# A change to a kernel

A Trainium2 kernel in raw Bass. Each change is traced through the code before it is run; then its result is given, and at the end why.

## The inputs

From the reference program:

~~~python
D_MODEL = 1024
BATCH = 1
SEQ = 256
DEPTH = 2
N_MIXERS = 2
NORM_EPS = 1e-6
GDN_K_HEADS = 8
GDN_V_HEADS = 16
GDN_HEAD_K = 128
GDN_HEAD_V = 128
GDN_CONV = 4
GDN_CHUNK = 64
GDN_QK = GDN_K_HEADS * GDN_HEAD_K
GDN_V = GDN_V_HEADS * GDN_HEAD_V
GDN_CONV_DIM = 2 * GDN_QK + GDN_V
GDN_PROJ = GDN_CONV_DIM + GDN_V + 2 * GDN_V_HEADS
SC_WIDTH = 2 * D_MODEL
SC_CONV = 3
SC_PROJ = 4 * SC_WIDTH
N_GDN_LAYERS = (DEPTH + 1) // 2
N_SC_LAYERS = DEPTH // 2
DEPTH_2 = 1
RET_HEADS = D_MODEL // 256
RET_QK_DIM = D_MODEL
RET_V_DIM = 2 * D_MODEL
RET_HEAD_QK = RET_QK_DIM // RET_HEADS
RET_HEAD_V = RET_V_DIM // RET_HEADS
RET_CHUNK = 128
ROPE_BASE = 10000.0
GN_EPS = 1e-5
CONV_DIM = D_MODEL
CONV_WIDTH = 31
LN_EPS = 1e-5
RMS_EPS = 1e-6
IN_SPLITS = (RET_QK_DIM, RET_QK_DIM, RET_V_DIM, RET_V_DIM, CONV_DIM, CONV_DIM, CONV_DIM, D_MODEL, D_MODEL)
IN_WIDTH = sum(IN_SPLITS)
_drawn_inputs = setup_inputs
def setup_inputs(seed=0):
    out = dict(first_inputs(seed))
    for name, value in second_inputs(seed + 1).items():
        if name != "x":
            out[name + "_2"] = value
    return out
def setup_inputs(seed=0):
    import zlib
    import numpy as np
    out = dict(_drawn_inputs(seed))
    spreads = {}
    factors = {'b_ada_2': 4.65,
     'pre_norm_g_2': 8.0,
     'conv_b_2': 23.637,
     'conv_ln_g_2': 8.0,
     'conv_ln_b_2': 42.948,
     'post_norm_g_2': 8.0}
    for name, (base, spread) in spreads.items():
        noise = np.random.default_rng([zlib.crc32(name.encode()), seed]).standard_normal(out[name].shape)
        drawn = base * np.exp(spread * noise) if base else spread * noise
        out[name] = __import__('jax').numpy.asarray(drawn.astype(out[name].dtype))
    for name, factor in factors.items():
        out[name] = (out[name] * factor).astype(out[name].dtype)
    return out
~~~

## The kernel

This version passes the check below. Parts that the changes do not touch are left out, as marked.

~~~python
import math
from contextlib import ExitStack
import numpy as np
import concourse.bass as bass
from concourse import mybir
F32 = mybir.dt.float32
F32R = mybir.dt.float32r
I32 = mybir.dt.int32
ACT = mybir.ActivationFunctionType
ALU = mybir.AluOpType
AX_X = mybir.AxisListType.X
P = 128
SEQ = 256
NT = SEQ // P
D = 1024
KT = D // P
KH2 = KT // 2
# ... lines 18 to 43 left out
CC = 256
# ... lines 45 to 51 left out
FIRST_BANK = {"conv_out": 2, "w_out": 2}
OUT_PIECES = 2
HANDED = [name for before, name in zip(ORDER, ORDER[1:]) if READ_BY[name] != READ_BY[before]]
FIRST = {}
# ... lines 56 to 62 left out
assert COUNT["sc_in"] == 4 * KT
# ... lines 64 to 69 left out
def build(nc, x_in, pre_norm_w, post_norm_w, gdn_w_in, gdn_conv_w, gdn_A_log, gdn_dt_bias, gdn_norm_w, gdn_w_out,
# ... lines 71 to 73 left out
    with ctx:
        def sem(name):
            return ctx.enter_context(nc.semaphore(name))
# ... lines 77 to 79 left out
        def at(name, offset, shape, dt=F32):
            return nc.alloc_sbuf_tensor_at(name, shape, dt, offset=offset)
# ... lines 82 to 89 left out
                n *= s
            return at(name, room(n), shape, dt)
        K = 1024
        o_raw = top[0]
        raw = [new(f"w_raw{s}", [P, KT, CC]) for s in range(RING)]
        w_hi = [new(f"w_hi{s}", [P, KH2, CC], F32R) for s in range(4)]
# ... lines 96 to 102 stand in the diff
        const = new("const", [P, C_LOW + 1, P])
        ident, ones = const[:, C_ID, :], const[:, C_ONE, :]
        o_row = room(4 * K)
        row = at("row", o_row, [P, D])
        nw_col = new("nw_col", [P, 1])
        par = new("par", [P, 4, P])
# ... lines 109 to 124 left out
        xn = at("xn", o_ar, [P, NT, D])
        hx = at("hx", o_ar + 8 * K, [P, KT, SEQ])
        junk = at("junk", o_ar + 8 * K, [P, NT, D])
        vecs = at("vecs", o_ada + 4 * K, [P, 4, P])
        qkvT = at("qkvT", o_ar, [P, 4 * KT, SEQ])
        zo = at("zo", o_ar + 32 * K, [P, NT, GV])
        PT = at("PT", o_ar + 48 * K, [P, NT, VH, P])
        cacc = [at(f"cacc{s}", o_yT + (24 + 2 * s) * K, [P, 2, SEQ]) for s in range(2)]
        sq = [at(f"sq{s}", o_yT + (28 + 2 * s) * K, [P, 2, SEQ]) for s in range(2)]
        ba_raw = at("ba_raw", o_ar + 32 * K, [P, KT, P])
        ba_hi = at("ba_hi", o_ar + 36 * K, [P, KT, P], F32R)
        ba_lo = at("ba_lo", o_ar + 40 * K, [P, KT, P], F32R)
        gz, gl, gs = (at(f"gate{s}", o_ar + (44 + s) * K, [P, SEQ]) for s in range(3))
# ... lines 138 to 143 left out
        S = [qkvT[:, 0:VH, 0:P], S1[:, :, :]]
# ... lines 145 to 151 left out
        kdec, R, U, V, s1 = (at(n, o_hT + 2 * s * K, [P, HG, P]) for s, n in enumerate(("kdec", "R", "U", "V", "s1")))
        qS = [at(f"qS{q}", o_hT + (10 + 2 * q) * K, [P, HG, P]) for q in range(2)]
        osq = [at("osq0", o_hT + 14 * K, [P, HG, P]), at("osq1", o_ada + 4 * K, [P, HG, P])]
        sc_u = at("sc_u", o_ar + 16 * K, [P, 2, SEQ])
        sc_cu = at("sc_cu", o_ar + 18 * K, [P, 2, SEQ])
        sc_v = at("sc_v", o_ar + 20 * K, [P, 2, SEQ])
# ... lines 158 to 163 stand in the diff
        qkT = at("qkT", o_q, [P, 2 * KT, SEQ])
        vt = at("vt", o_q + 16 * K, [P, NT, 2 * D])
        o_t = o_q + 32 * K
        st = at("st", o_t, [P, RH, 3 * P])
        glu, rp1, rp2 = (at(n, o_t + 2 * s * K, [P, 2, SEQ]) for s, n in enumerate(("glu", "rp1", "rp2")))
        lnm = at("lnm", o_t + 7 * K, [P, 2, SEQ])
        cT_hi, cT_lo = at("cT_hi", o_ar, [P, KT, SEQ], F32R), at("cT_lo", o_q + 24 * K, [P, KT, SEQ], F32R)
# ... lines 171 to 177 left out
        pos_i = at("pos_i", o_ar + 28 * K, [P, SEQ], I32)
        ang, turn = at("ang", o_ar + 29 * K, [P, SEQ]), at("turn", o_ar + 30 * K, [P, 2, SEQ])
        gdiag = at("gdiag", o_q, [P, KT, P])
        ln_sum = [at(f"ln_sum{s}", o_t + (9 + 2 * s) * K, [P, 2, SEQ]) for s in range(2)]
        psum = ctx.enter_context(nc.psum_tensor("psum", [P, 8, 512], F32))
        def bank(b, inner=SEQ):
            return psum[:, b, :].rearrange("p (a n) -> p a n", n=inner)
        raw_ready = [sem(f"raw_ready{s}") for s in range(RING)]
        hi_ready, lo_ready = sem("hi_ready"), sem("lo_ready")
        half_done = sem("half_done")
        bank_free = sem("bank_free")
# ... lines 189 to 191 left out
        vecs_loaded, small_loaded, ba_loaded, rope_loaded = (
            sem(n) for n in ("vecs_loaded", "small_loaded", "ba_loaded", "rope_loaded"))
# ... lines 194 to 226 left out
            sem(n) for n in ("w6_done", "z6_ready", "s6_done", "s6_ready"))
        kdec_ready, u_done, u_ready, o0_done, s1_done, s1_ready = (
            sem(n) for n in ("kdec_ready", "u_done", "u_ready", "o0_done", "s1_done", "s1_ready"))
        ks_done, r_ready, qs_ready, vn_done, vn_ready, o1_done = (
            sem(n) for n in ("ks_done", "r_ready", "qs_ready", "vn_done", "vn_ready", "o1_done"))
        oa_ready, ob_ready, osqa_ready, osqb_ready, o_var = (
# ... lines 233 to 240 stand in the diff
        rp_step = sem("rp_step")
        sco_done, st_ready, ro_done, gn_step, gn_ready = (
            sem(n) for n in ("sco_done", "st_ready", "ro_done", "gn_step", "gn_ready"))
        rg_ready = sem("rg_ready")
        ln_sum_step = sem("ln_sum_step")
# ... lines 246 to 277 left out
        def _(sp):
# ... lines 279 to 282 left out
            def chunk(g, slot, src, wait=True):
                if wait:
                    sp.wait_ge(lo_ready, g * 2 - 2 * (RING - 1))
                o = raw[slot][:, :, :] if src.shape[-1] == CC else wide(raw[slot])
                sp.dma_start(o, src).then_inc(raw_ready[slot], 16)
            def phase(name, where, with_ada=False, start=0, of=cols):
                g0 = FIRST[name]
# ... lines 290 to 411 left out
            for t in range(NT):
                for q in range(OUT_PIECES):
                    c = slice(q * D // OUT_PIECES, (q + 1) * D // OUT_PIECES)
# ... lines 415 to 419 left out
        def _(pe):
            def product(o, l_hi, l_lo, r_hi, r_lo, start, stop):
                pe.matmul(o, l_hi, r_hi, start=start, stop=False, skip_group_check=True)
                pe.matmul(o, l_hi, r_lo, start=False, stop=False, skip_group_check=True)
                return pe.matmul(o, l_lo, r_hi, start=False, stop=stop, skip_group_check=True)
            def chunk(i, g0, j, b, a_hi, a_lo, k0, channels, part, operand=None):
                o = bank(b)
                if part is None:
                    pe.wait_ge(bank_free, i * 4 + (g0 + j + 1))
                elif part == 0:
                    pe.wait_ge(bank_free, i * 4 + (g0 + j + 2))
                for h in range(2):
                    s = j % 2 * 2 + h
                    pe.wait_ge(lo_ready, i * 8 + (2 * (g0 + j) + h + 1))
                    for m in range(2):
                        mine = slice(m * P, (m + 1) * P)
                        for k in range(KH2):
                            ka = k0 + h * KH2 + k
                            if operand is not None and m == 0 and k % 2 == 0:
                                ready, before = operand
                                pe.wait_ge(ready, before + (h * KH2 + k) // 2 + 1)
                            first = m == 0 and h == 0 and k == 0 and part != 1
                            last = h == 1 and k == KH2 - 1 and part != 0
                            if channels:
                                mm = product(o[:, m, :], w_hi[s][:, k, mine], w_lo[s][:, k, mine], a_hi[:, ka, :], a_lo[:, ka, :], first, last)
# ... lines 445 to 450 stand in the diff
                    ka = k + 2 * h + e
                    mm = product(psum[:, b + m, :], a_hi[:, ka, mine], a_lo[:, ka, mine], wide(w_hi[s])[:, e, :], wide(w_lo[s])[:, e, :],
                                 start and h == 0 and e == 0, stop and h == 1 and e == 1)
                return mm
            def wide_half(g, h, b, a_hi, a_lo, k, start, stop, operand=None):
                if operand is not None:
                    pe.wait_ge(operand[0], operand[1] + k // 2 + h + 1)
                pe.wait_ge(lo_ready, 2 * g + h + 1)
                for m in range(NT):
                    mm = wide_piece(g, h, m, b, a_hi, a_lo, k, start, stop)
                mm.then_inc(half_done, 1)
            def wide_last(g, b, a_hi, a_lo, k, operand=None):
                for m in range(NT):
                    for h in range(2):
                        if m == 0:
                            if operand is not None:
                                pe.wait_ge(operand[0], operand[1] + k // 2 + h + 1)
                            pe.wait_ge(lo_ready, 2 * g + h + 1)
                        mm = wide_piece(g, h, m, b, a_hi, a_lo, k, False, True)
                        if m:
                            mm.then_inc(half_done, 1)
                        elif h:
                            mm.then_inc(first_done, 1)
            def wide_phase(name, a_hi, a_lo, operand=None, beside=None, upto=None):
                g0 = FIRST[name]
                for c in range(upto or COUNT[name]):
                    g = g0 + c
                    if c % 2 == 0:
                        pe.wait_ge(bank_free, g + 2)
                    if name == ORDER[-1] and c == COUNT[name] - 1:
                        wide_last(g, (FIRST_BANK[name] + c - 1) % 4, hT_hi, hT_lo, KH2)
                        return
                    b = 4 if name == "z" and c >= Z_AHEAD - 1 else (FIRST_BANK.get(name, 0) + c - c % 2) % 4
                    for h in range(2):
                        wide_half(g, h, b, a_hi, a_lo, c % 2 * KH2, c % 2 == 0, c % 2 == 1, operand if c < 2 else None)
                    if beside is not None:
                        beside(c)
            def wide_deep(name, a_hi, a_lo, operand, start=0):
                g0 = FIRST[name]
                for c in range(start, COUNT[name]):
                    if c % 4 == 0:
                        pe.wait_ge(bank_free, g0 + c // 2 + 2)
                    if c == COUNT[name] - 1:
                        wide_last(g0 + c, c // 4 * 2, a_hi, a_lo, c % 4 * KH2)
                        return
                    for h in range(2):
                        wide_half(g0 + c, h, c // 4 * 2, a_hi, a_lo, c % 4 * KH2, c % 4 == 0, c % 4 == 3, operand if c < 4 else None)
            def phase(name, a_hi, a_lo, channels, deep=False, operand=None, beside=None, loop_beside=None):
                g0 = FIRST[name]
                if name in HANDED and ORDER[ORDER.index(name) - 1] in DEEP:
                    pe.wait_ge(bank_free, 4 + g0)
                if deep:
# ... lines 503 to 509 stand in the diff
                        if beside is not None:
                            beside(4 * i + j)
                        if i_beside is not None:
                            loop_beside(i_beside, j)
                if beside is not None:
                    for i in range(COUNT[name] // 4):
                        step(i)
                elif loop_beside is not None:
# ... lines 518 to 527 left out
            def pre_norm(n, fill=(0, 0)):
                for t in range(NT):
                    keep_clock(fill[t])
                    for k in range(KT):
                        if k % KH2 == 0:
                            pe.wait_ge(xn_ready, (NT * n + t) * 2 + k // KH2 + 1)
# ... lines 534 to 538 left out
            pe.transpose(psum[:, 7, 0:2 * KT], vecs[0:2 * KT, 1, :], ident[0:2 * KT, 0:2 * KT]).then_inc(small_turned, 1)
            pe.wait_ge(taps_loaded, 16)
            pe.transpose(psum[:, 3, 0:P], vecs[:, 0, :], ident).then_inc(small_turned, 1)
            pre_norm(0)
            def squares(n):
                pe.wait_ge(sq_ready, n + 1)
                for m in range(2):
                    for t in range(NT):
                        col = n // 4 * (NT * KH) + t * KH + 2 * (n % 4) + m
                        mm = pe.matmul(psum[:, 7, col:col + 1], sq[n % 2][:, m, t * P:(t + 1) * P], ones[:, 0:1], start=True, stop=True)
# ... lines 549 to 573 left out
            def beside_qkv(c):
# ... lines 575 to 600 left out
                if c == 10:
                    pe.wait_ge(nb_ready, 1)
                    pe.wait_ge(e_ready, 4)
                    pe.transpose(psum[0:NT * VH, 6, 0:P], nb[:, :, :].rearrange("p t n -> p (t n)"), ident).then_inc(small_turned, 1)
# ... lines 605 to 631 left out
            def level5_w(n):
                p, c = GROUPS[n]
                if n == 0:
                    pe.wait_ge(bank_free, 4 + FIRST["z"] + Z_AHEAD - 1)
# ... lines 636 to 677 left out
            def apply(p, stage):
# ... lines 679 to 683 left out
                if stage == 1:
# ... lines 685 to 688 left out
                    if p == 1:
                        pe.wait_ge(bank_free, 4 + FIRST["gdn_out"])
# ... lines 691 to 726 left out
            for r in range(ROUNDS):
                if r < 8:
                    level5_w(r)
                if r < 4:
                    g, h, m = FIRST["z"] + Z_AHEAD, r // 2, r % 2
                    pe.wait_ge(lo_ready, 2 * g + h + 1)
                    mm = wide_piece(g, h, m, 4, hT_hi, hT_lo, KH2, False, True)
                    if m:
                        mm.then_inc(half_done, 1)
# ... lines 736 to 830 left out
        def _(act):
# ... lines 832 to 842 left out
            def chunks(name, each=None, unroll=False, ahead=0, held=0, upto=None):
                g0 = FIRST[name]
# ... lines 845 to 896 left out
            def y_norm(n, name):
                mid, last = COUNT[name] // 2 - 1, COUNT[name] - 1
                b0 = FIRST_BANK.get(name, 0)
                def each(i, j, done):
                    c = 4 * i + j
                    if c == mid:
                        y_square(n, b0, 0, 0)
                        y_square(n, b0, 0, 1).then_inc(bank_free, COUNT[name] // 2)
                    if c == last:
# ... lines 906 to 912 left out
                        y_square(n, b, 1, 1).then_inc(bank_free, COUNT[name] // 2)
                        act.wait_ge(bank_free, 4 + FIRST[name] + COUNT[name])
# ... lines 915 to 942 left out
            def silu(c):
                act.wait_ge(bank_free, 4 + c + 1)
                act.activation(qkvT[:, 2 * QKV[c]:2 * QKV[c] + 2, :], cacc[c % 2][:, :, :], ACT.Silu).then_inc(qkv_ready, 1)
# ... lines 946 to 952 left out
            for c in range(COUNT["qkv"]):
                split_hi(0, 0, c + 1, 1)
                if c == 6:
                    act.wait_ge(l2_sum, KT // 2)
                    act.activation(lnss[:, :, :].rearrange("p t n -> p (t n)"), psum[:, 7, 0:NT * KH], ACT.Ln, bias=eps_r[:, :]).then_inc(lnss_ready, 1)
# ... lines 958 to 960 left out
                if c == 11:
                    act.wait_ge(small_turned, 4)
                    act.activation(nbT[:, :], psum[0:NT * VH, 6, 0:P], ACT.Copy).then_inc(nbT_ready, 1)
                act.wait_ge(half_done, 2 * c + 6)
# ... lines 965 to 970 left out
                if c == 1:
                    act.wait_ge(ba_loaded, 32)
                    act.activation(ba_hi[:, :, :], ba_raw[:, :, :], ACT.Copy).then_inc(ba_hi_ready, 1)
# ... lines 974 to 977 left out
                if c == 3:
# ... lines 979 to 981 left out
                    act.activation(bg[0:VH, :], psum[0:VH, 6, 0:SEQ], ACT.Sigmoid).then_inc(beta_ready, 1)
# ... lines 983 to 990 left out
            def beside_z(i, j, done):
# ... lines 992 to 994 left out
                if j % 2:
                    act.wait_ge(half_done, done)
                    act.activation(zo[:, :, c // 2 * CW2:(c // 2 + 1) * CW2], psum[:, j - 1:j + 1, :], ACT.Silu).then_inc(bank_free, 2)
# ... lines 998 to 1005 left out
                if c == 0:
                    for n in range(2):
                        act.wait_ge(k_turned, n + 1)
                        act.activation(ktok[:, HG * n:HG * (n + 1), :], bank(5 + n, P), ACT.Copy).then_inc(ktok_ready, 1)
# ... lines 1010 to 1019 left out
            def level6(n):
                p, c = GROUPS[n]
                act.wait_ge(s6_done, n + 1)
                act.activation(S[c][0:2 * BS, HG * p:HG * (p + 1), 2 * BS:P], bank(3, 2 * BS)[0:2 * BS, 0:HG, :], ACT.Copy).then_inc(s6_ready, 1)
            def apply(p, stage):
                b0, b1 = (bank(b - 2 * (p % 2), P) for b in (6, 7))
                if stage == 1:
                    act.wait_ge(u_done, p + 1)
                    act.activation(U[:, :, :], b0, ACT.Copy).then_inc(u_ready, 1)
                if stage == 2:
# ... lines 1030 to 1034 left out
                    act.activation(s1[:, :, :], b0, ACT.Copy).then_inc(s1_ready, 1)
                if stage == 3:
# ... lines 1037 to 1039 left out
                    for a in range(HG):
                        h = HG * p + a
                        i = act.activation(qS[p % 2][:, a, :], b1[:, a, :], ACT.Copy, scale=eg[:, 1, h:h + 1])
                    i.then_inc(qs_ready, 1)
                if stage == 4:
                    act.wait_ge(vn_done, p + 1)
                    act.activation(V[:, :, :], b0, ACT.Copy).then_inc(vn_ready, 1)
# ... lines 1047 to 1051 left out
                if stage == 6:
                    hs = slice(HG * p, HG * (p + 1))
                    act.wait_ge(o_var, p + 1)
                    act.activation(o_rs[:, :, hs], o_ss[:, :, hs], ACT.Sqrt).then_inc(o_std, 1)
            def turn_y(q):
                for kp in (2 * q, 2 * q + 1):
                    act.wait_ge(yT_turned, kp + 1)
                    act.activation(yT_hi[:, 2 * kp:2 * kp + 2, :], bank(2 + kp % 2), ACT.Copy, scale=nw_col[:, :]).then_inc(yhi_ready, 1)
            for r in range(ROUNDS):
                if r == 4:
                    act.wait_ge(half_done, 4 + 2 * FIRST["gdn_out"])
                    act.activation(zo[:, :, 3 * CW2:4 * CW2], psum[:, 4:6, :], ACT.Silu).then_inc(bank_free, 2)
# ... lines 1064 to 1072 left out
                    level6(r - 3)
                for at_r, j, h in OUT_SPLITS:
                    if r == at_r:
                        split_hi(FIRST["gdn_out"], 0, j, h)
            chunks("gdn_out", y_norm(0, "gdn_out"), unroll=True, ahead=2, held=1)
            pre_norm(1, lambda k: gain1[:, KT + k:KT + k + 1])
# ... lines 1079 to 1097 stand in the diff
            def beside_sc_out(i, j, done):
                halves(i, j, done)
                if i == 1 and j == 0:
                    act.wait_ge(ang_ready, 1)
                    act.activation(trig[:, :, :], turn[:, :, :], ACT.Sin).then_inc(trig_ready, 1)
                    act.activation(warm[:, 0:1], eps_r[:, :], ACT.Sqrt)
# ... lines 1104 to 1106 left out
            def glu_each(i, j, done):
                if j % 2 == 0:
                    act.wait_ge(half_done, done)
# ... lines 1110 to 1112 left out
            def tokens_out(dst, func):
                def each(i, j, done):
                    if j % 2:
                        act.wait_ge(half_done, done)
                        act.activation(dst[:, :, bass.ds(i * 1024 + j // 2 * CW2, CW2)], psum[:, j - 1:j + 1, :], func).then_inc(bank_free, 2)
                return each
            def channels_out(dst, func):
                def each(i, j, done):
                    act.wait_ge(half_done, done)
                    act.activation(dst[:, bass.ds(i * 8 + 2 * j, 2), :], bank(j), func).then_inc(bank_free, 1)
                return each
            chunks("v", tokens_out(vt, ACT.Copy))
            z_ret = tokens_out(zr, ACT.Silu)
            def group_norm(h):
# ... lines 1127 to 1131 left out
                for t in range(NT):
# ... lines 1133 to 1135 left out
                    act.activation(og[t][:, :], psum[:, 4 + n % 4, :], ACT.Identity, scale=grs[:, t:t + 1], bias=gnm[:, t:t + 1]).then_inc(gn_ready, 1)
# ... lines 1137 to 1148 left out
            def split_two(q):
                for kp in (2 * q, 2 * q + 1):
# ... lines 1151 to 1153 left out
                    act.activation(yT_hi[:, 2 * kp:2 * kp + 2, :], bank(4 + kp % 4), ACT.Copy).then_inc(yhi_ready, 1)
# ... lines 1155 to 1157 left out
            def layer_norm(i, j, done):
# ... lines 1159 to 1164 left out
                if c == 3:
                    act.wait_ge(var_done, 1)
                    act.activation(lnm[:, 1, :], psum[:, 7, 0:SEQ], ACT.Sqrt, scale=1.0 / D, bias=eps_n[:, :]).then_inc(ln_step, 1)
# ... lines 1168 to 1172 left out
                if c == 5:
                    for q in range(KT // 2):
                        pair = slice(2 * q, 2 * q + 2)
                        act.wait_ge(lnz_ready, q + 1)
                        act.activation(cT_hi[:, pair, :], cv[:, pair, :], ACT.Copy).then_inc(chi_ready, 1)
            chunks("ret_out", layer_norm, unroll=True)
            act.activation(warm[:, 1:2], eps_r[:, :], ACT.Sqrt)
            def merged(i, j, done):
                act.wait_ge(mg_ready, j + 1)
                act.activation(hT_hi[:, 2 * j:2 * j + 2, :], rp2[:, :, :], ACT.Copy).then_inc(mhi_ready, 1)
# ... lines 1183 to 1185 left out
        def _(pool):
# ... lines 1187 to 1190 left out
            pool.tensor_scalar(keep[:, :], const[:, C_LOW, :], -1.0, 1.0, ALU.mult, ALU.add).then_inc(filled, 1)
# ... lines 1192 to 1194 left out
            for n in range(NT * NPAIR):
                p, c = n // NT, n % NT
                mine = PT[:, c, HG * p:HG * (p + 1), :]
                pool.wait_ge(pt_ready, n + 1)
                pool.tensor_tensor(mine, mine, heads(keep[:, :], HG), ALU.mult).then_inc(masked, 1)
# ... lines 1200 to 1204 left out
            pool.wait_ge(lo_ready, 2 * (FIRST["z"] + 7))
# ... lines 1206 to 1208 left out
            for p in range(NPAIR):
                if p == 0:
                    pool.wait_ge(half_done, 4 + 2 * FIRST["gdn_out"])
# ... lines 1212 to 1226 left out
            pool.tensor_tensor(ln_sum[0][:, :, :], cv[:, 0:2, :], cv[:, 2:4, :], ALU.add).then_inc(ln_sum_step, 1)
            pool.wait_ge(ln_sum_step, 1)
            pool.wait_ge(cv_step, CW * 6)
            pool.tensor_tensor(ln_sum[0][:, :, :], ln_sum[0][:, :, :], cv[:, 4:6, :], ALU.add).then_inc(ln_sum_step, 1)
            pool.wait_ge(a2_ready, 2)
            pool.tensor_tensor(ln_sum[1][:, :, :], a2[:, 0:2, :], a2[:, 2:4, :], ALU.add).then_inc(ln_sum_step, 1)
            pool.wait_ge(ln_sum_step, 3)
            pool.wait_ge(a2_ready, 3)
            pool.tensor_tensor(ln_sum[1][:, :, :], ln_sum[1][:, :, :], a2[:, 4:6, :], ALU.add).then_inc(ln_sum_step, 1)
        @block.vector
        def _(dve):
            def part_lo(o, whole, hi):
                return dve.tensor_tensor(o, whole, hi.bitcast(F32), ALU.subtract)
            def split_lo(g0, i, j, h):
# ... lines 1241 to 1243 left out
                dve.wait_ge(hi_ready, i * 8 + (2 * (g0 + j) + h + 1))
                part_lo(w_lo[s][:, :, :], raw[j % RING][:, h * KH2:(h + 1) * KH2, :], w_hi[s][:, :, :]).then_inc(lo_ready, 1)
            def chunks(name, each=None, unroll=False, before_last=None, ahead=0, held=0, upto=None):
                g0 = FIRST[name]
                def step(i):
                    for j in range(4 if upto is None else min(4, upto - 4 * i)):
# ... lines 1250 to 1253 left out
                        if j == 0 and name in HANDED and READ_BY[name] == "dve":
                            dve.wait_ge(bank_free, 4 + g0)
# ... lines 1256 to 1266 left out
            def normed(n, t):
                steps = (NT * n + t) * 2
                dve.wait_ge(pre_ss, steps + 1)
                dve.tensor_scalar(part[:, t:t + 1], ss[:, 2 * t:2 * t + 1], RMS_EPS, None, ALU.add).then_inc(pre_rstd, 1)
# ... lines 1271 to 1301 left out
            def y_piece(n, b, block, t):
                columns = slice(block * CW2, (block + 1) * CW2)
                dve.wait_ge(row_loaded, 16 * (n + 1))
                dve.tensor_tensor(xn[:, t, columns], psum[:, b + t, :], row[:, columns], ALU.mult).then_inc(y_ready, 1)
            def x_next(n, t):
# ... lines 1307 to 1309 left out
                for q in range(OUT_PIECES):
                    c = slice(q * D // OUT_PIECES, (q + 1) * D // OUT_PIECES)
                    dve.scalar_tensor_tensor(out=x[:, t, c], in0=xn[:, t, c], scalar=rstd[:, 2 + t:3 + t], in1=x[:, t, c],
                                             op0=ALU.mult, op1=ALU.add).then_inc(x_ready, 1)
            def y_norm(n, name, between=None):
                mid, last = COUNT[name] // 2 - 1, COUNT[name] - 1
                b0, g0 = FIRST_BANK.get(name, 0), FIRST[name]
                def each(i, j, done):
                    c = 4 * i + j
                    if c == mid:
                        dve.wait_ge(half_done, done)
# ... lines 1321 to 1325 left out
                    if c == last:
# ... lines 1327 to 1330 left out
                        dve.wait_ge(half_done, done)
# ... lines 1332 to 1345 left out
            dve.memset(gain2[:, 0:1], 0.0).then_inc(bank_free, 4)
            dve.memset(gain2[:, 1:2], 0.0).then_inc(half_done, 4)
            dve.wait_ge(small_turned, 1)
            dve.tensor_copy(gain1[:, :], psum[:, 7, 0:2 * KT]).then_inc(small_ready, 1)
            dve.wait_ge(small_ready, 1)
            def between():
                dve.wait_ge(small_turned, 2)
                dve.tensor_copy(par[:, 0, :], psum[:, 3, 0:P]).then_inc(small_ready, 1)
# ... lines 1354 to 1358 left out
            def taps(c):
                dve.wait_ge(tap0, c + 1)
                n = 0
                for tap in range(GCONV - 2, -1, -1):
                    s = GCONV - 1 - tap
                    for m in range(2):
# ... lines 1365 to 1373 left out
                        else:
                            a.then_inc(bank_free, 1)
# ... lines 1376 to 1387 left out
            for c in range(COUNT["qkv"]):
                if c == 6:
# ... lines 1390 to 1399 left out
                    dve.tensor_tensor(wdec[:, :], psum[:, 6, SEQ:SEQ + VH], ngk[:, 0, :], ALU.add).then_inc(wd_sub, 1)
# ... lines 1401 to 1405 left out
                if c == 3:
                    dve.wait_ge(small_loaded, SMALL)
                    dve.wait_ge(ba_done, 1)
                    dve.tensor_scalar(gz[gr, :], psum[gr, 6, 0:SEQ], acols[gr, 1:2], None, ALU.add).then_inc(gate_v, 1)
                    dve.wait_ge(gate_v, 1)
                    dve.scalar_tensor_tensor(out=gl[gr, :], in0=gz[gr, :], scalar=-1.0, in1=gz[gr, :], op0=ALU.mult, op1=ALU.max).then_inc(gate_v, 1)
                if c == 4:
                    dve.wait_ge(gate_a, 3)
                    dve.scalar_tensor_tensor(out=gs[gr, :], in0=gz[gr, :], scalar=0.0, in1=gs[gr, :], op0=ALU.max, op1=ALU.add).then_inc(gate_v, 1)
# ... lines 1415 to 1417 left out
                    for t in range(NT):
                        cs = slice(t * P, (t + 1) * P)
                        dve.tensor_tensor_scan(bg[gr, cs], const[gr, C_ONE, :], gz[gr, cs], 0.0, ALU.mult, ALU.add).then_inc(g_ready, 1)
                    dve.wait_ge(small_turned, 3)
                    dve.tensor_copy(par[:, 1:4, :].rearrange("p a n -> p (a n)")[:, 0:376], psum[:, 5, 0:376]).then_inc(small_ready, 1)
# ... lines 1423 to 1433 left out
            def solve_op(j, second):
# ... lines 1435 to 1437 left out
                mine = outer[:, 0:n * m].rearrange("p (r c) -> p r c", c=m)
                dve.wait_ge(solve_step, 2 * j + 1 + second)
                if not second:
                    col = L3[:, j, j + 1:BS].rearrange("p (r c) -> p r c", c=1).to_broadcast([P, n, m])
                    row_j = T3[:, j:j + 1, 0:m].to_broadcast([P, n, m])
                    dve.tensor_tensor(mine, col, row_j, ALU.mult).then_inc(solve_step, 1)
                else:
                    dve.tensor_tensor(T3[:, j + 1:BS, 0:m], T3[:, j + 1:BS, 0:m], mine, ALU.add).then_inc(solve_step, 1)
# ... lines 1446 to 1451 left out
            def beside_z(i, j, done):
# ... lines 1453 to 1465 left out
                if c == 5:
                    dve.wait_ge(l2_sum, KT)
                    dve.tensor_scalar(epsq[:, :, :].rearrange("p t n -> p (t n)"), psum[:, 7, NT * KH:2 * NT * KH], RMS_EPS, RMS_EPS * HD,
                                      ALU.add, ALU.mult).then_inc(epsq_ready, 1)
# ... lines 1470 to 1493 left out
            def apply(p, stage):
# ... lines 1495 to 1506 left out
                if stage == 5:
                    dve.wait_ge(o1_done, p + 1)
                    dve.tensor_tensor(qS[p % 2][:, :, :], b1, qS[p % 2][:, :, :], ALU.add).then_inc(o1_ready, 1)
                if stage == 6:
# ... lines 1511 to 1513 left out
                    for t in range(NT):
                        both = over(epsq[:, t, 2 * p:2 * p + 2], P, 2)
                        ss4 = twos(o_ss[:, t, hs])
                        i = dve.scalar_tensor_tensor(out=ss4, in0=ss4, scalar=1.0 / HD, in1=both, op0=ALU.mult, op1=ALU.add)
# ... lines 1518 to 1525 left out
            def turn_y(q):
                for kp in (2 * q, 2 * q + 1):
                    pair = slice(2 * kp, 2 * kp + 2)
# ... lines 1529 to 1544 left out
                        split_lo(FIRST["gdn_out"], 0, j, h)
            chunks("gdn_out", y_norm(0, "gdn_out"), unroll=True, ahead=2, held=1)
            pre_norm(1, lambda k: gain1[:, KT + k:KT + k + 1])
            split_lo(FIRST["sc_in"], 0, 1, 0)
            def ada_rows(i, s):
                dve.wait_ge(ada_ready[s], i * 16 + 16)
# ... lines 1551 to 1589 stand in the diff
                dve.wait_ge(mod_done, 1)
                dve.tensor_tensor(mod[:, 0:2 * KT], psum[:, 0, 0:2 * KT], par[:, 1, V_BADA:V_BADA + 2 * KT], ALU.add).then_inc(mod_ready, 1)
                dve.wait_ge(mod_ready, 1)
                dve.scalar_tensor_tensor(out=gain2[:, :], in0=mod[:, KT:2 * KT], scalar=1.0, in1=par[:, 1, V_PRE2:V_PRE2 + KT],
                                         op0=ALU.add, op1=ALU.mult).then_inc(gain2_ready, 1)
                dve.wait_ge(gain2_ready, 1)
            def angles():
# ... lines 1597 to 1610 left out
                angle(dve.tensor_scalar(cos_t, ang[:, :], 1.0 / (2 * pi), magic, ALU.mult, ALU.add))
                angle(dve.tensor_scalar(cos_t, cos_t, magic, None, ALU.subtract))
                for c in (c1, c2, c3):
                    angle(dve.scalar_tensor_tensor(out=ang[:, :], in0=cos_t, scalar=-c, in1=ang[:, :], op0=ALU.mult, op1=ALU.add))
                lim = float(np.nextafter(np.float32(pi), np.float32(0)))
                angle(dve.tensor_scalar(sin_t, ang[:, :], lim, -lim, ALU.min, ALU.max))
                angle(dve.tensor_scalar(ang[:, :], ang[:, :], pi / 2, None, ALU.add))
                angle(dve.tensor_scalar(cos_t, ang[:, :], pi, -2 * pi, ALU.is_gt, ALU.mult))
                angle(dve.tensor_tensor(cos_t, cos_t, ang[:, :], ALU.add))
# ... lines 1620 to 1629 left out
            dve.tensor_tensor(mod[:, gates], psum[:, 2, gates], par[:, 1, V_BADA + 2 * KT:V_BADA + 3 * KT], ALU.add).then_inc(mod_ready, 1)
# ... lines 1631 to 1633 left out
            def conv_op(pair, tap, e):
# ... lines 1635 to 1637 left out
                if tap == 0 and e == 0:
                    dve.wait_ge(bank_free, 4 + FIRST["glu"] + 2 * pair + 2)
                if tap == 0:
                    dve.tensor_scalar(cv[:, n, :], src, w, col(V_CB, n), ALU.mult, ALU.add).then_inc(cv_step, 1)
                else:
                    dve.wait_ge(cv_step, step - 1)
                    dve.scalar_tensor_tensor(out=cv[:, n, :], in0=src, scalar=w, in1=cv[:, n, :], op0=ALU.mult, op1=ALU.add).then_inc(cv_step, 1)
# ... lines 1645 to 1648 left out
            def glu_each(i, j, done):
                c = 4 * i + j
                if j % 2:
                    dve.wait_ge(half_done, done)
                    dve.wait_ge(glu_ready, i * 2 + (j // 2 + 1))
                    dve.tensor_tensor(aP[:, bass.ds(i * 4 + j // 2 * 2, 2), CPAD:CPAD + SEQ], bank(j), (glu, rp1)[j // 2][:, :, :],
                                      ALU.mult).then_inc(bank_free, 2)
# ... lines 1656 to 1662 left out
                if c == 6:
                    dve.wait_ge(gate_row, 1)
                    dve.wait_ge(row_loaded, 16 * 3)
                    for s in range(2):
                        half = slice(512 * s, 512 * (s + 1))
                        dve.tensor_tensor(row[:, half], row[:, half], psum[:, 4 + s, :], ALU.mult).then_inc(row_mul, 1)
# ... lines 1669 to 1671 left out
            def rotate(i, j, done):
                c = 4 * i + j
                conv_share(3)
                dve.wait_ge(half_done, done)
                dve.tensor_tensor(rp1[:, :, :], bank(j), cos2, ALU.mult)
                dve.tensor_tensor(rp2[:, :, :], bank(j), sin2, ALU.mult).then_inc(bank_free, 1)
                dve.wait_ge(bank_free, 4 + FIRST["qk"] + c + 1)
                dve.tensor_tensor(qkT[:, 2 * c:2 * c + 1, :], rp1[:, 0:1, :], rp2[:, 1:2, :], ALU.subtract)
                dve.tensor_tensor(qkT[:, 2 * c + 1:2 * c + 2, :], rp2[:, 0:1, :], rp1[:, 1:2, :], ALU.add).then_inc(rp_step, 1)
                dve.wait_ge(rp_step, c + 1)
            dve.wait_ge(bank_free, 4 + FIRST["qk"])
            chunks("qk", rotate, unroll=True)
            def decayed(i, j, done):
                c = 4 * i + j
                conv_share(9 if c < RH else 8)
                if c < RH:
                    dve.wait_ge(sco_done, c + 1)
                    dve.tensor_tensor(st[:, c, :], psum[:, 4 + c, 0:3 * P], decay[:, c, :], ALU.mult).then_inc(st_ready, 1)
            dve.wait_ge(decay_loaded, 16)
            dve.wait_ge(bank_free, 4 + FIRST["v"])
# ... lines 1692 to 1697 left out
            def group_norm(i, j, done):
# ... lines 1699 to 1704 left out
                dve.bn_stats(gst[:, t, :], psum[:, 4 + n % 4, :]).then_inc(gn_step, 1)
# ... lines 1706 to 1727 left out
            def layer_norm(i, j, done):
# ... lines 1729 to 1731 left out
                if c == 1:
                    dve.wait_ge(mean_done, 1)
                    dve.tensor_scalar(lnm[:, 0, :], psum[:, 6, 0:SEQ], 1.0 / D, None, ALU.mult).then_inc(ln_mean, 1)
# ... lines 1735 to 1748 left out
                if j % 2:
                    dve.wait_ge(half_done, done)
                    b = 2 * i + j // 2
                    o = gab[:, 2 * b:2 * b + 2, :]
                    dve.tensor_tensor(o, bank(j // 2), o, ALU.mult).then_inc(bank_free, 2)
# ... lines 1754 to 1758 left out
            def merged(i, j, done):
# ... lines 1760 to 1762 left out
                dve.wait_ge(half_done, done)
                dve.tensor_tensor(rp2[:, :, :], bank((FIRST_BANK["conv_out"] + j) % 4), gab[:, KT + 2 * j:KT + 2 * j + 2, :], ALU.mult).then_inc(bank_free, 1)
                dve.wait_ge(bank_free, 4 + FIRST["conv_out"] + j + 1)
                dve.tensor_tensor(rp2[:, :, :], rp2[:, :, :], gab[:, pair, :], ALU.add).then_inc(mg_ready, 1)
                dve.wait_ge(mg_ready, j + 1)
                dve.wait_ge(mhi_ready, j + 1)
                part_lo(hT_lo[:, pair, :], rp2[:, :, :], hT_hi[:, pair, :]).then_inc(mop_ready, 1)
# ... lines 1770 to 1818 left out
~~~

## The check

Each version is built for the chip and then run in the instruction-level simulator with its race detector on. The run must end, and the outputs must be finite and agree with the reference within bounds. A version can fail by a data race, a semaphore race, a deadlock, NaN or inf, wrong values, a read of memory that it has not written, or a refusal by the build. The simulator fills memory that was never written with NaN and refuses most reads of bytes that still belong to an earlier tile.

## Change 1, to the kernel above

~~~diff
--- before.py
+++ after.py
@@ -96,7 +96,8 @@
         w_lo = [new(f"w_lo{s}", [P, KH2, CC], F32R) for s in range(4)]
         x = new("x", [P, NT, D])
         o_hT, o_yT, o_ada, o_ar = room(16 * K), room(32 * K), room(8 * K), room(64 * K)
-        hT_hi, hT_lo = at("hT_hi", o_hT, [P, KT, SEQ], F32R), at("hT_lo", o_hT + 8 * K, [P, KT, SEQ], F32R)
+        hT = at("hT", o_hT, [P, 2, KT, SEQ], F32R)
+        hT_hi, hT_lo = hT[:, 0, :, :], hT[:, 1, :, :]
         yT_hi, yT_lo = at("yT_hi", o_yT, [P, 2 * KT, SEQ], F32R), at("yT_lo", o_yT + 16 * K, [P, 2 * KT, SEQ], F32R)
         ada = [at(f"ada{s}", o_ar + (44 + 4 * s) * K, [P, D]) for s in range(ADA)]
         ada_sum = at("ada_sum", o_ar + 32 * K, [P, ADA, D])
@@ -158,6 +159,9 @@
         sc_y = at("sc_y", o_ar + 22 * K, [P, 2, SEQ])
         sc_z = at("sc_z", o_ar + 24 * K, [P, 2, SEQ])
         sc_yz = at("sc_yz", o_ar + 26 * K, [P, 2, SEQ])
+        sc_cb = at("sc_cb", o_ar + 4 * K, [P, 2, SEQ])
+        sc_zs = at("sc_zs", o_ar + 6 * K, [P, 2, SEQ])
+        sc_part = at("sc_part", o_ar, [P, 2, 2, SEQ])
         aP = at("aP", o_ar, [P, KT, CPAD + SEQ])
         cv = at("cv", o_ar + 9728, [P, KT, SEQ])
         o_q = o_ar + 9728 + 8 * K
@@ -233,8 +237,7 @@
             sem(n) for n in ("oa_ready", "ob_ready", "osqa_ready", "osqb_ready", "o_var"))
         o_rstd, og_ready = sem("o_rstd"), sem("og_ready")
         yT_turned, yhi_ready, y_op_ready = sem("yT_turned"), sem("yhi_ready"), sem("y_op_ready")
-        sc_u_ready, sc_v0, sc_step, sc_z_ready = (
-            sem(n) for n in ("sc_u_ready", "sc_v0", "sc_step", "sc_z_ready"))
+        sc_cu_ready, sc_act, sc_step = sem("sc_cu_ready"), sem("sc_act"), sem("sc_step")
         mod_done, mod_ready, gain2_ready = sem("mod_done"), sem("mod_ready"), sem("gain2_ready")
         glu_ready, ang_step, ang_ready, trig_ready = (
             sem(n) for n in ("glu_ready", "ang_step", "ang_ready", "trig_ready"))
@@ -445,6 +448,20 @@
                             else:
                                 mm = product(o[:, m, :], a_hi[:, ka, mine], a_lo[:, ka, mine], w_hi[s][:, k, :], w_lo[s][:, k, :], first, last)
                     mm.then_inc(half_done, 1)
+            def chunk_apart(i, g0, j, operand=None):
+                pe.wait_ge(bank_free, i * 4 + (g0 + j + 1))
+                for h in range(2):
+                    s = j % 2 * 2 + h
+                    pe.wait_ge(lo_ready, i * 8 + (2 * (g0 + j) + h + 1))
+                    for m in range(2):
+                        o, mine = psum[:, 2 * j + m, :], slice(m * P, (m + 1) * P)
+                        for k in range(KH2):
+                            ka = h * KH2 + k
+                            if operand is not None and m == 0 and k % 2 == 0:
+                                pe.wait_ge(operand[0], operand[1] + ka // 2 + 1)
+                            pe.matmul(o, w_hi[s][:, k, mine], hT[:, :, ka, :], start=ka == 0, stop=False, skip_group_check=True)
+                            mm = pe.matmul(o[:, 0:SEQ], w_lo[s][:, k, mine], hT_hi[:, ka, :], start=False, stop=ka == KT - 1, skip_group_check=True)
+                    mm.then_inc(half_done, 1)
             def wide_piece(g, h, m, b, a_hi, a_lo, k, start, stop):
                 s, mine = g % 2 * 2 + h, slice(m * P, (m + 1) * P)
                 for e in range(2):
@@ -503,7 +520,9 @@
                     pe.wait_ge(*operand)
                 def step(i, i_beside=None):
                     for j in range(4):
-                        if deep:
+                        if name == "sc_in":
+                            chunk_apart(i, g0, j, operand if j == 0 else None)
+                        elif deep:
                             chunk(i, g0, j, j // 2, a_hi, a_lo, j % 2 * KT, channels, j % 2, operand if j == 1 else None)
                         else:
                             chunk(i, g0, j, (FIRST_BANK.get(name, 0) + j) % 4, a_hi, a_lo, 0, channels, None, operand if j == 0 else None)
@@ -1079,19 +1098,19 @@
             split_hi(FIRST["sc_in"], 0, 1, 0)
             def sc_each(i, j, done):
                 g = FIRST["sc_in"]
-                if j == 0:
-                    act.wait_ge(half_done, done)
-                    act.activation(sc_u[:, :, :], bank(0), ACT.Copy).then_inc(sc_u_ready, 1)
                 if j == 2:
-                    act.wait_ge(bank_free, i * 4 + (4 + g + 2))
+                    act.wait_ge(sc_cu_ready, i + 1)
                     for m in range(2):
                         w = par[:, 1, bass.ds(i * 2 + (V_SC + (SCONV - 1) * 16 + m), 1)]
                         a = act.activation(sc_v[:, m, :], sc_cu[:, m, :], ACT.Copy, scale=w)
-                    a.then_inc(sc_v0, 1)
+                    a.then_inc(sc_act, 1)
+                act.wait_ge(half_done, done)
+                act.wait_ge(bank_free, i * 4 + (4 + g + j - 1))
+                act.activation(sc_part[:, j % 2, :, :], psum[:, 2 * j:2 * j + 2, SEQ:2 * SEQ], ACT.Copy).then_inc(sc_act, 1)
                 if j == 3:
-                    act.wait_ge(half_done, done)
-                    act.activation(sc_z[:, :, :], bank(3), ACT.Silu).then_inc(sc_z_ready, 1)
                     act.wait_ge(bank_free, i * 4 + (4 + g + 4))
+                    act.activation(sc_z[:, :, :], sc_zs[:, :, :], ACT.Silu).then_inc(sc_act, 1)
+                    act.wait_ge(sc_step, i * 6 + 6)
                     act.activation(yT_hi[:, bass.ds(i * 2, 2), :], sc_yz[:, :, :], ACT.Copy).then_inc(yhi_ready, 1)
             chunks("sc_in", sc_each)
             halves = y_norm(1, "sc_out")
@@ -1551,39 +1570,46 @@
                 dve.wait_ge(ada_used, i * ADA + (s + 1))
                 dve.scalar_tensor_tensor(out=ada_sum[:, s, :], in0=ada[s][:, :], scalar=par[:, 1, bass.ds(i + V_C, 1)], in1=ada_sum[:, s, :],
                                          op0=ALU.mult, op1=ALU.add).then_inc(ada_used, 1)
+            def sc_whole(o, i, j, done):
+                dve.wait_ge(half_done, done)
+                dve.wait_ge(sc_act, i * 6 + (1, 2, 4, 5)[j])
+                dve.tensor_tensor(o[:, :, :], psum[:, 2 * j:2 * j + 2, 0:SEQ], sc_part[:, j % 2, :, :], ALU.add).then_inc(bank_free, 1)
             def sc_each(i, j, done):
                 g = FIRST["sc_in"]
                 if j == 0:
                     ada_rows(i, 0)
+                    sc_whole(sc_u, i, 0, done)
                 if j == 1:
                     ada_rows(i, 1)
-                    dve.wait_ge(half_done, done)
-                    dve.wait_ge(sc_u_ready, i + 1)
-                    dve.tensor_tensor(sc_cu[:, :, :], bank(1), sc_u[:, :, :], ALU.mult).then_inc(bank_free, 2)
+                    sc_whole(sc_cb, i, 1, done)
+                    dve.wait_ge(bank_free, i * 4 + (4 + g + 2))
+                    dve.tensor_tensor(sc_cu[:, :, :], sc_cb[:, :, :], sc_u[:, :, :], ALU.mult).then_inc(sc_cu_ready, 1)
                 if j == 2:
-                    dve.wait_ge(sc_v0, i + 1)
+                    dve.wait_ge(sc_act, i * 6 + 3)
                     n = 0
                     for tap in range(SCONV - 2, -1, -1):
                         s = SCONV - 1 - tap
                         for m in range(2):
                             if n >= 2:
-                                dve.wait_ge(sc_step, i * 4 + (n - 1))
+                                dve.wait_ge(sc_step, i * 6 + (n - 1))
                             o = sc_v[:, m, s:SEQ]
                             dve.scalar_tensor_tensor(out=o, in0=sc_cu[:, m, 0:SEQ - s],
                                                      scalar=par[:, 1, bass.ds(i * 2 + (V_SC + tap * 16 + m), 1)],
                                                      in1=o, op0=ALU.mult, op1=ALU.add).then_inc(sc_step, 1)
                             n += 1
-                    dve.wait_ge(half_done, done)
-                    dve.wait_ge(sc_step, i * 4 + 4)
-                    dve.tensor_tensor(sc_y[:, :, :], bank(2), sc_v[:, :, :], ALU.mult).then_inc(bank_free, 1)
+                    sc_whole(sc_cb, i, 2, done)
+                    dve.wait_ge(bank_free, i * 4 + (4 + g + 3))
+                    dve.wait_ge(sc_step, i * 6 + 4)
+                    dve.tensor_tensor(sc_y[:, :, :], sc_cb[:, :, :], sc_v[:, :, :], ALU.mult).then_inc(sc_step, 1)
                 if j == 3:
-                    dve.wait_ge(sc_z_ready, i + 1)
-                    dve.wait_ge(bank_free, i * 4 + (4 + g + 3))
-                    dve.tensor_tensor(sc_yz[:, :, :], sc_y[:, :, :], sc_z[:, :, :], ALU.mult).then_inc(bank_free, 1)
+                    sc_whole(sc_zs, i, 3, done)
+                    ada_rows(i, 2)
+                    dve.wait_ge(sc_act, i * 6 + 6)
+                    dve.wait_ge(sc_step, i * 6 + 5)
+                    dve.tensor_tensor(sc_yz[:, :, :], sc_y[:, :, :], sc_z[:, :, :], ALU.mult).then_inc(sc_step, 1)
                     dve.wait_ge(yhi_ready, i + (KT + 1))
                     pair = bass.ds(i * 2, 2)
                     part_lo(yT_lo[:, pair, :], sc_yz[:, :, :], yT_hi[:, pair, :]).then_inc(y_op_ready, 1)
-                    ada_rows(i, 2)
             dve.wait_ge(small_ready, 3)
             chunks("sc_in", sc_each)
             def shift_scale_gate():
~~~

### Trace

1. Hunks in order.
 - `hT` becomes one tile [P, 2, KT, SEQ] at `o_hT`, with `hT_hi` and `hT_lo` as views.
 - `sc_part` (o_ar+0..4K), `sc_cb` (4..6K) and `sc_zs` (6..8K) are new.
 - Semaphores `sc_u_ready`, `sc_v0`, `sc_z_ready` go; `sc_cu_ready`, `sc_act` come.
 - `chunk_apart` puts sc_in chunk j in banks 2j and 2j+1, and `step` selects it.
 - ACT `sc_each` copies columns 256..511 to `sc_part`.
 - DVE `sc_whole` adds the halves. `sc_step` goes from 4 to 6 per trip, and `ada_rows(i, 2)` moves ahead of `sc_yz`.

2. `hT` layout. It takes 2·8·256·4 = 16 KiB, the reserved 16K. The lo half starts at 8 KiB, the old address. The views are still indexed as [:, pair, :], and `part_lo` bitcasts a slice, as before. Every earlier writer through the old names reaches the same bytes.

3. Matmul operands. `hT[:, :, ka, :]` is [128, 2, 256] with steps 2048 and 1 elements, so it has 512 moving columns. The output is `psum[:, 2j+m, :]`, 512 fp32, exactly one 2 KiB bank. Does the builder accept a 3-D moving operand against a 2-D output? The counts match, and the Trainium skill (PSUM) limits an output to one bank, which holds. The printed lines do not show whether the builder compares shapes, so a small risk remains. Both operands are F32R.

4. Accumulation. At ka=0, `start=ka == 0` clears and writes the whole bank: hi·hi in 0..255, w_hi·a_lo in 256..511. The second matmul adds w_lo·a_hi to 0..255, whose bits are set. Each m has its own bank, so no start clears a neighbour's group. ka=1..7 add. The last wide matmul has stop False and columns 256..511 never see a stop; `skip_group_check=True` is set, and the Trainium skill (PSUM) says last_mm has no observable effect. The sum of the two halves is the same three products. `half_done` still rises twice per chunk.

5. PE against readers. Chunk (i, j) waits `bank_free >= 4i+g0+j+1`. The base is 4 and chunk c freed gives 4+c+1, so this means the chunk four back is freed, which used the same pair. First trip, j=0: g0+1 needs the second gdn_out increment, because after mid the count is g0. At i=7, j=3 it means chunk (6, 3).

6. Banks 4..7 are new to sc_in. Could pre_norm transposes still be unread there? Chunk 0 waits all four operand counts (`ka // 2 + 1` up to 4) before it ends, and chunk 2 writes bank 4 later in PE order. The operand already covered both hi and lo in the old `product`. Bank 1 is now written after only the first operand pair, where the old code wrote it after chunk 0. The transposes' bank numbers are left out. `par[:, 0, :]` is read from bank 3 in `between`, which hints at high banks, but it is not settled.

7. The next phase. With `wide_deep`, sc_out c=0 waits g0'+2. That total means sc_in's last j=0 and j=1 are freed; it writes banks 0,1, which are j=0's pair. c=4 waits g0'+4, everything freed, then banks 2,3. The banks fit. The mod matmuls' own waits are left out; they target banks 0 and 2.

8. `sc_act` by hand, trip i: j=0 part 1; j=1 part 2; j=2 scaled copy 3, part 4; j=3 part 5, Silu 6. `sc_whole` waits (1, 2, 4, 5)[j]; the taps wait 3; `sc_yz` waits 6. All match. Trip 7 adds 42 throughout.

9. `sc_part` slot reuse. ACT waits `i*4 + (4+g+j-1)`, which is chunk j-2 freed. For i=1, j=0 that is 4+g+3, trip 0's j=2 freed, the last user of slot 0. For i=0 it is already met. ACT reads a bank before DVE does, ordered by `sc_act`, so the same bank is never read by both at once. Only one DVE operand is PSUM.

10. `sc_step`: four taps, `sc_y` 5, `sc_yz` 6. Tap waits n-1 with n=2 give 1, with n=3 give 2. `sc_y` waits 4, `sc_yz` waits 5, ACT's final copy waits 6. On the next trip the base is 6.

11. RAW and reuse of scratch.
 - `sc_cu` waits bank_free 4+g+2, which covers `sc_u` and `sc_cb`.
 - `sc_cb` is rewritten at j=2 after `sc_act` 3, which follows `sc_cu_ready`; its earlier read is complete. At the next j=1 the `sc_y` read was waited by `sc_step` 5.
 - `sc_zs` is read after bank_free 4+g+4 and rewritten after `sc_act` 6.
 - `sc_v` is rewritten by ACT after it waited `sc_step` 6, past the `sc_y` read.
 - `sc_yz` is read by `part_lo` after `yhi_ready`, which follows step 6. The next `sc_yz` write comes after DVE has waited `bank_free` 4+g+2 of the next trip, an increment on its own instruction behind that `part_lo`.

12. The o_ar 0..8K bytes belong to `xn`. The first `sc_part` write waits `half_done` for chunk 0, which PE reaches after its transposes of `xn`. Matmuls complete in order, so those reads are over. Later `xn` writes by DVE in sc_out follow its `sc_act` waits. `aP` also overlaps, but `xn` is rewritten in sc_out, so padding it earlier could not have worked. `hx` and `junk` start at 8K and `sc_u` at 16K.

13. Deadlock. Does moving `ada_rows(i, 2)` close a cycle? It now precedes `sc_yz`, so ACT's last copy waits on that DMA. On DVE it stays in the same step with no weight split crossed. The splits' placement in `chunks` is left out, but the matching `split_hi`/`split_lo` prologues suggest both engines run alike. DVE j=0 now waits chunk 0's `half_done`, and PE needs only splits already issued. ACT j=2 waits `sc_cu_ready`, given at DVE j=1, which needs ACT's j=1 part. No cycle shows.

14. Semaphore ownership: `bank_free` is raised in sc_in by DVE alone, 1 per chunk, 4 per trip as before. `sc_act` is ACT only, `sc_cu_ready` and `sc_step` DVE only.

15. Weighing. No fault follows from the printed lines. The riskiest new access is bank 1 and banks 4..7 next to the pre_norm transposes. The operand waits close banks 4..7; bank 1 rests on unseen lines. The 3-D to 2-D matmul shape is the other remainder. A pass is expected.

Verdict before the run: it passes the check (chance of passing: 80 in 100).

### Result

The version passed the check.

## Why change 1 passed

A near version failed with a data race:

~~~text
RaceCondition: Single-core race (core 0)
WRITE(sc_cb_149) without proper synchronization with prior op WRITE(pos_i_171) that updates rope_loaded to 16, but this WRITE only waited on rope_loaded >= 0. The prior op is SDMA packets on HWDGE queue of SP (qSPDynamicHW) engines 0,1,2,3,4,5,6,7,8,9,10,11,12,13,14,15 (#143 on engine 0).
Prior Instruction I-416 :  SP DMACopy out=[dt.int32@pos_i_171_set:[[256, 128], [1, 256]]] in=[dt.int32@in_positions_2_dram_set:[[0, 128], [1, 256]]] queue=qSPDynamicHW mode=Copy oob_is_err=True cce_op=AluOpType.bypass single_packet=False ant_dge_precooked=True  update:S[rope_loaded]+=16
[cut]
~~~

From that version to this one:

~~~diff
--- before.py
+++ after.py
@@ -160,6 +160,6 @@
         sc_z = at("sc_z", o_ar + 24 * K, [P, 2, SEQ])
         sc_yz = at("sc_yz", o_ar + 26 * K, [P, 2, SEQ])
-        sc_cb = at("sc_cb", o_ar + 28 * K, [P, 2, SEQ])
-        sc_zs = at("sc_zs", o_ar + 30 * K, [P, 2, SEQ])
+        sc_cb = at("sc_cb", o_ar + 4 * K, [P, 2, SEQ])
+        sc_zs = at("sc_zs", o_ar + 6 * K, [P, 2, SEQ])
         sc_part = at("sc_part", o_ar, [P, 2, 2, SEQ])
         aP = at("aP", o_ar, [P, KT, CPAD + SEQ])
~~~

The place where this could most easily have broken is the address of the new scratch. The window `o_ar` is shared, and `pos_i` occupies 28K to 29K, `ang` 29K to 30K, `turn` 30K to 32K. The near version put `sc_cb` at 28K to 30K and `sc_zs` at 30K to 32K. Its message names the pair: the DMA on the SP queue that writes `pos_i` and adds 16 to `rope_loaded`, and a write of `sc_cb` that had only waited for `rope_loaded >= 0`. The overlap of `sc_zs` with `turn` is read from the code; the message does not name it.

The passing version uses `o_ar + 4 * K` and `o_ar + 6 * K`, inside `xn` (0 to 8K), clear of the rope input. Old `xn` bytes are finished by then: PE reads them in `pre_norm` before the sc_in matmuls, and `sc_whole` writes only after `dve.wait_ge(half_done, done)`. The Trainium skill on TensorE says matmuls start and complete in program order, so that count covers the earlier transposes. At the end of a trip, `dve.wait_ge(sc_act, i * 6 + 6)` shows ACT has read `sc_zs` before DVE goes on towards the next `xn` write.

The deciding rule, from the message: a write and a DMA that fills the same bytes must be ordered, here by a wait for the DMA before the write or by the DMA's issuer waiting for the write before it starts the DMA.

On a chip. No chip run of this version is shown, and a pass in the simulator leaves that open.

The trace in hindsight. The forecast was right. Step 12 decided it: it named `xn` as the tenant of 0 to 8K and closed its reads with `half_done`. It never set the addresses against `pos_i`, `ang` and `turn`, the overlap that broke the near version.

Step 6 is false in "after only the first operand pair": in chunk 0, m=0 with h=0 waits at k=0 and k=2, counts 1 and 2, before m=1 writes bank 1, so two pairs are ready. Its remark on high banks is a guess over left-out transposes.

Step 7 rests on left-out waits of the mod matmuls, and step 13 on the left-out split placement. The result settles for the simulator the doubts on the 3-D moving operand and bank 1.

To carry over. When scratch is added inside a shared SBUF window, list every tensor mapped on those bytes, including DMA destinations prefetched for a later phase, and find the wait that orders each one against every new write and read, the last trip's included.
